# A change to a kernel

A Trainium2 kernel in raw Bass. Each change is traced through the code before it is run; then its result is given, and at the end why.

## The inputs

From the reference program:

~~~python
D_MODEL = 1024
BATCH = 1
SEQ = 1024
DEPTH = 1
DEC_BATCH = 1
DEC_SEQ = 512
PAST_LEN = 128
N_ATT_HEADS = 4
ATT_QK_DIM = 64
ATT_V_DIM = 2 * ATT_QK_DIM
ATT_QK_WIDTH = N_ATT_HEADS * 2 * ATT_QK_DIM
ATT_WIDTH = N_ATT_HEADS * ATT_V_DIM
Q_BLOCK = 128
REL_BUCKETS = 32
REL_MAX_DIST = 128
SSM_D_INNER = D_MODEL
SSM_HEAD_DIM = 64
SSM_HEADS = SSM_D_INNER // SSM_HEAD_DIM
SSM_GROUPS = 2
SSM_HEADS_PER_GROUP = SSM_HEADS // SSM_GROUPS
SSM_STATE = 64
SSM_CONV = 3
SSM_CHUNK = 128
CONV_CH = SSM_D_INNER + 2 * SSM_GROUPS * SSM_STATE
IN_WIDTH = 2 * ATT_QK_WIDTH + ATT_WIDTH + SSM_D_INNER + CONV_CH + 2 * SSM_HEADS
N_EXPERTS = 16
CAPACITY_FACTOR = 2
EXPERT_FF = D_MODEL
PLE_DIM = 256
EPS = 1e-6
kernel_name = 'hybrid_diffattn_ssd_ec_encoder'
~~~

The reference program's inputs, by name, type and shape:

~~~text
x_prompt: float32 [1, 1024, 1024]
x_sample: float32 [1, 512, 1024]
p_prompt: float32 [1, 1, 1024, 256]
p_sample: float32 [1, 1, 512, 256]
rel_bias: float32 [32, 8]
g_mix: float32 [1, 1024]
w_in: float32 [1, 1024, 3872]
conv_w: float32 [1, 3, 1280]
conv_b: float32 [1, 1280]
dt_bias: float32 [1, 2, 16]
a_log: float32 [1, 2, 16]
d_skip: float32 [1, 16]
g_ssm_norm: float32 [1, 1024]
lam_params: float32 [1, 4, 64]
g_subln: float32 [1, 128]
w_att_up: float32 [1, 512, 1024]
w_ssm_up: float32 [1, 1024, 1024]
w_gate: float32 [1, 1024, 2048]
b_gate: float32 [1, 2048]
w_out: float32 [1, 1024, 1024]
g_ffn: float32 [1, 1024]
w_router: float32 [1, 1024, 16]
w_exp_gate: float32 [1, 16, 1024, 1024]
w_exp_up: float32 [1, 16, 1024, 1024]
w_exp_down: float32 [1, 16, 1024, 1024]
w_ple_gate: float32 [1, 1024, 1024]
b_ple_gate: float32 [1, 1024]
w_ple_proj: float32 [1, 256, 1024]
g_final: float32 [1024]
~~~

## The kernel

This version passes the check below. Parts that the changes do not touch are left out, as marked.

~~~python
import math
from contextlib import ExitStack
import concourse.bass as bass
from concourse import mybir
from concourse.alu_op_type import AluOpType as ALU
F32 = mybir.dt.float32
F32R = mybir.dt.float32r
U32 = mybir.dt.uint32
ACT = mybir.ActivationFunctionType
X = mybir.AxisListType.X
P = 128
D = 1024
# ... lines 13 to 15 left out
TT = T // P
# ... lines 17 to 21 left out
SH, SP_, SG, SN = 16, 64, 2, 64
# ... lines 23 to 34 left out
    def __init__(self, eng, sem, base=0):
        self.eng, self.sem, self.base, self.n = eng, sem, base, 0
# ... lines 37 to 48 left out
    def sem(name):
        used.append(nc.alloc_semaphore(prefix + name))
        return used[-1]
# ... lines 52 to 70 left out
def turn_and_split(nc, rows, gain_row, ident, u_hi, u_lo, w_in, table, one_hot, w_raw, w_hi, w_lo, line):
# ... lines 72 to 77 left out
    with ExitStack() as ctx:
        sb = lambda n, s, d=F32: ctx.enter_context(nc.sbuf_tensor("nu_" + n, s, d))
        sem = stage_semaphores(nc, ctx, "nu_")
# ... lines 81 to 94 left out
        def _(pool):
            pool.dma_start(gain[:], gain_row.to_broadcast([P, W])).then_inc(consts_in, 16)
# ... lines 97 to 108 left out
        def _(act):
            def squares(n):
# ... lines 111 to 116 left out
                act.activation(root[:, s:s + 1], ssq[:, s:s + 1], ACT.Sqrt, bias=eps[:, 0:1], scale=1.0 / W).then_inc(rooted, 1)
# ... lines 118 to 120 left out
            for n in range(TT):
# ... lines 122 to 128 left out
                if n == LINE_COPY:
                    act.wait_ge(line_made, LINE // BLK)
                    act.activation(line, ps_line[:].rearrange("p b c -> p (b c)"), ACT.Copy, scale=-1.0).then_inc(line_copied, 1)
# ... lines 132 to 175 left out
def project(nc, u_hi, u_lo, w_in, w_raw, w_hi, w_lo, line, ident, qkT_d, v_d, zgT_d, xbcT_d, dt_d, line_d, w_gate, gate_tiles, gw_raw, gw_hi, gw_lo):
# ... lines 177 to 196 left out
    with ExitStack() as ctx:
        sb = lambda n, s, d=F32: ctx.enter_context(nc.sbuf_tensor(n, s, d))
        sem = stage_semaphores(nc, ctx, "pj_")
# ... lines 200 to 209 left out
        def _(sp):
# ... lines 211 to 216 left out
            sp.dma_start(line_d, line.unsqueeze(1).to_broadcast([MAPS, REP, LINE])).then_inc(line_out, 16)
# ... lines 218 to 340 left out
def convolve(nc, u_hi, u_lo, w_gate, gate_tiles, w_raw, w_hi, w_lo, gst, g_out, xbcT_d, taps_d, ident, xb_d, bcT_d, g_d, dt_d, dt_bias, a_log, tri_d, decay_d, wgt, etot):
# ... lines 342 to 350 left out
    NC, H = TT, SH
    SERIES = [1.0 / n for n in (17, 15, 13, 11, 9, 7, 5, 3)]
    PREP = 3 + 5 + len(SERIES) - 1 + 5
    with ExitStack() as ctx:
        sb = lambda n, s, d=F32: ctx.enter_context(nc.sbuf_tensor("cv_" + n, s, d))
        sem = stage_semaphores(nc, ctx, "cv_")
# ... lines 357 to 359 left out
        tri, ones = sb("tri", [P, 4, P]), sb("ones", [P, P])
        dtb, alog, amp = sb("dtb", [P, 2 * H]), sb("alog", [P, 2 * H]), sb("amp", [P, 2 * H])
        dtr, mag, ex, num, sq, acc, dts, a_, acs, be, rest = (sb(n, [P, NC, 2 * H]) for n in ("dtr", "mag", "ex", "num", "sq", "acc", "dts", "a", "acs", "be", "rest"))
# ... lines 363 to 371 left out
        ones_set, parts_out = sem("ones_set"), sem("parts_out")
# ... lines 373 to 375 left out
        sums = lambda b: ps[:, 0, b * BLK:b * BLK + NC * 2 * H].rearrange("p (c h) -> p c h", c=NC)
# ... lines 377 to 388 left out
        def _(dve):
# ... lines 390 to 408 left out
            dve.memset(ones[:], 1.0).then_inc(ones_set, 1)
            dve.wait_ge(consts_in, 64)
            p = Chain(dve, prep)
            every = lambda t: t[:].unsqueeze(1).to_broadcast([P, NC, 2 * H])
# ... lines 413 to 447 left out
        def _(act):
# ... lines 449 to 456 left out
            act.activation(ex[:], mag[:], ACT.Exp, scale=-1.0).then_inc(prep_exp, 1)
# ... lines 458 to 493 left out
        def _(pe):
            for n in range(STEPS):
# ... lines 496 to 509 left out
                if n == 2:
                    pe.wait_ge(ones_set, 1)
                    pe.wait_ge(prep, PREP - 1)
                    for b, w in ((ACUM, (0, 1)), (REST, (2, 3))):
                        for d in range(2):
                            last = pe.matmul(sums(b)[:, :, d * H:(d + 1) * H], tri[:, w[d]], a_[:, :, d * H:(d + 1) * H], start=True, stop=True)
                        last.then_inc(sums_done, 1)
                    pe.matmul(sums(TOT), ones[:], a_[:], start=True, stop=True).then_inc(sums_done, 1)
# ... lines 518 to 543 left out
        def _(sp):
# ... lines 545 to 549 left out
            for out, src in ((dtr[:], dt_d.rearrange("(c p) h -> p c h", p=P)), (dtb[:], dt_bias.to_broadcast([P, 2 * H])), (alog[:], a_log.to_broadcast([P, 2 * H])), (tri[:], tri_d)):
# ... lines 551 to 575 left out
def finish_gates(nc, u_hi, u_lo, w_gate, gate_tiles, w_raw, w_hi, w_lo, gst, g_out, g_d, qkT_d, line_d, lam_params, raw, q_hi, q_lo, k_hi, k_lo, bias0, lam):
    BW = 2 * T1 - P
    w_view = w_gate.rearrange("(k p) c -> p k c", p=P)
    FIRST = len(gate_tiles) // 2
    UNITS = [(i, col, blk) for i, col in enumerate(gate_tiles) if i >= FIRST for blk in range(NB)]
    NG = len(UNITS)
    DONE = FIRST * NB // 2
    PIECES = [(t, b) for b in range(NB) for t in range(2)]
    PIECE_AT = {4 + i: i for i in range(len(PIECES))}
    with ExitStack() as ctx:
        sb = lambda n, s, d=F32: ctx.enter_context(nc.sbuf_tensor("fg_" + n, s, d))
        sem = stage_semaphores(nc, ctx, "fg_")
# ... lines 588 to 595 left out
        def _(sp):
            def load_w(t):
                sp.wait_ge(w_split, t - FIRST - 1)
                sp.dma_start(w_raw[:, t % 2], w_view[:, :, gate_tiles[t] * P:(gate_tiles[t] + 1) * P]).then_inc(w_landed[t % 2], 16)
            sp.dma_start(lp[:], lam_params.to_broadcast([P, 4, QK])).then_inc(lam_in, 16)
            sp.dma_start(raw[:, 0], qkT_d[0]).then_inc(qk_landed, 16)
            sp.dma_start(raw[:, 1], qkT_d[HEADS]).then_inc(qk_landed, 16)
            for n, (i, col, blk) in enumerate(UNITS):
                if blk == 0 and i + 2 < 2 * FIRST:
# ... lines 605 to 613 left out
        def _(act):
            def split_hi(t):
                act.wait_ge(w_landed[t % 2], 16 * ((t - FIRST) // 2)) if t > FIRST + 1 else None
                act.wait_ge(g_full, NB * (t - FIRST - 1))
                act.activation(w_hi[:, t % 2], w_raw[:, t % 2], ACT.Copy).then_inc(w_hi_done, 1)
            act.preload_act_table(ACT.Exp)
            for n, (i, _, blk) in enumerate(UNITS):
                if n == 0:
                    act.activation(w_hi[:, 1], w_raw[:, 1], ACT.Copy).then_inc(w_hi_done, 1)
                elif blk == 0 and i + 1 < 2 * FIRST:
# ... lines 624 to 627 left out
                if n in PIECE_AT:
# ... lines 629 to 631 left out
                    act.activation((q_hi, k_hi)[t][:, 0, toks], raw[:, t, toks], ACT.Copy, scale=1.0 if t else -QK ** -0.5).then_inc(qk_hi, 1)
# ... lines 633 to 636 left out
        def _(dve):
            def split_lo(t):
                dve.wait_ge(w_hi_done, t - FIRST)
                dve.tensor_tensor(w_lo[:, t % 2], w_raw[:, t % 2], w_hi[:, t % 2].bitcast(F32), ALU.subtract).then_inc(w_split, 1)
            split_lo(FIRST + 1)
# ... lines 642 to 648 left out
            for n, (i, _, blk) in enumerate(UNITS):
                if n and blk == 0 and i + 1 < 2 * FIRST:
# ... lines 651 to 660 left out
        def _(pe):
            for n, (i, _, blk) in enumerate(UNITS):
                s, toks = n % 2, slice(blk * BLK, (blk + 1) * BLK)
                if i > FIRST:
                    pe.wait_ge(w_hi_done, i - FIRST)
# ... lines 666 to 668 left out
                for j, (w, u, k) in enumerate(terms):
                    if j == 2 * KT and i > FIRST:
                        pe.wait_ge(w_split, i - FIRST)
                    last = pe.matmul(ps_g[:, s], w[:, i % 2, k], u[:, k, toks], start=j == 0, stop=j == len(terms) - 1)
                last.then_inc(g_full, 1)
def attend(nc, qkT_d, v_d, line_d, ident, raw, q_hi, q_lo, k_hi, k_lo, bias0, lam, o_ssq, o_d, g_out):
# ... lines 675 to 684 left out
    with ExitStack() as ctx:
        sb = lambda n, s, d=F32: ctx.enter_context(nc.sbuf_tensor("at_" + n, s, d))
        sem = stage_semaphores(nc, ctx, "at_")
# ... lines 688 to 691 left out
        S = sb("S", [P, 2, 2, T1])
# ... lines 693 to 754 left out
        def _(act):
            act.preload_act_table(ACT.Exp)
            for k in range(STEPS):
                if k in pieces_at:
# ... lines 759 to 765 left out
                    act.activation((q_hi, k_hi)[t][:, hs, toks], raw[:, t, toks], ACT.Copy, scale=1.0 if t else -QK ** -0.5).then_inc(hi_split, 1)
                if k < NU:
                    L = UNITS[k][3]
                    for m in range(2):
                        act.wait_ge(least, 2 * k + m + 1)
                        act.activation(S[:, k % 2, m, 0:L], S[:, k % 2, m, 0:L], ACT.Exp, bias=low[:, k % 2, m:m + 1], scale=-1.0, accum_out=tot[:, k % 2, m:m + 1]).then_inc(exped, 1)
# ... lines 772 to 778 left out
                if k >= LATE:
# ... lines 780 to 788 left out
                    act.activation(squares[:, j % GROUP], ps_o[:, j % 2, 0:P], ACT.Square, scale=whole, accum_out=o_ssq[:, tile, head:head + 1])
                    act.activation(o[:, head % 2, g0 // P + b], ps_o[:, j % 2, 0:P], ACT.Copy, scale=whole).then_inc(o_copied, 1)
# ... lines 791 to 818 left out
        @block.tensor
        def _(pe):
            for k in range(NU + 3):
                if k < NU:
                    head, g0, b, L = UNITS[k]
                    hs, q0 = head % 2, g0 + b * P
                    if k % PER == 0 and head:
                        pe.wait_ge(lo_split, NP * head)
                    if k:
                        pe.wait_ge(least, 2 * k)
                    for c in range(L // BLK):
                        keys = slice(g0 + c * BLK, g0 + (c + 1) * BLK)
                        for i, (q, kk) in enumerate(((q_hi, k_hi), (q_hi, k_lo), (q_lo, k_hi))):
                            for m in range(2):
                                rows = slice(QK * m, QK * (m + 1))
                                last = pe.matmul(ps_s[:, m, c * BLK:(c + 1) * BLK], q[rows, hs, q0:q0 + P], kk[rows, hs, keys], start=i == 0, stop=i == 2)
                    last.then_inc(sc_full, 1)
                if 2 <= k < NU + 2:
                    j = k - 2
                    L = UNITS[j][3]
                    pe.wait_ge(mixed, j + 1)
                    if j == 0:
                        pe.wait_ge(consts_in, 16)
                    if j:
                        pe.wait_ge(aT_done, j)
                    for c in range(L // P):
                        last = pe.transpose(ps_t[:, c * P:(c + 1) * P], a[:, j % 2, c * P:(c + 1) * P], idn[:])
                    last.then_inc(turned, 1)
                if k >= 3:
                    j = k - 3
                    head, g0, b, L = UNITS[j]
                    pe.wait_ge(aT_done, j + 1)
                    if j % PER == 0:
                        pe.wait_ge(v_landed[head % 2], 16 * (head // 2 + 1))
                    if j >= 2:
                        pe.wait_ge(o_copied, j - 1)
                    for c in range(L // P):
                        last = pe.matmul(ps_o[:, j % 2, 0:P], aT[:, j % 2, c * P:(c + 1) * P], v[:, head % 2, g0 // P + c], start=c == 0, stop=c == L // P - 1)
                    last.then_inc(pv_full, 1)
def triangles():
    import numpy as np
    r, c = np.arange(P)[:, None], np.arange(P)[None, :]
    return np.stack([r <= c, r >= c, r > c, r < c], axis=1).astype(np.float32)
def scan_ssm(nc, xb_d, bcT_d, wgt, etot, zgT_d, d_skip, tri_d, ident, decay_d, yT_d, y_kept, var):
    NC, H, HQ, HG = TT, SH, 4, SH // SG
    QUADS = H // HQ
    XR = 4
    NG = H * SP_ // SG
    BT, CT = D // P, D // P + 1
    FAR = 1.0e30
    BOTH = 2 * H + 4
    FIRST, LAST = (0, TT1), (TT1 - 1, TT - 1)
    KEPT = BLK // P
    STORED = NC - KEPT
    chunk_at = lambda n: NC - 1 - n
    with ExitStack() as ctx:
        sb = lambda n, s, d=F32: ctx.enter_context(nc.sbuf_tensor("sc_" + n, s, d))
        sem = stage_semaphores(nc, ctx, "sc_")
        tri, ones, idn, idr = sb("tri", [P, 4, P]), sb("ones", [P, P]), sb("idn", [P, P]), sb("idr", [P, P], F32R)
        far, pick = sb("far", [P, 2, P], F32R), sb("pick", [P, H])
        dsk = sb("dsk", [P, H])
        x_in = sb("x_in", [P, XR, D + P])
        wide = sb("wide", [P, 2, H, P])
        prev, step_ = sb("prev", [P, NC, D]), sb("step_", [P, D])
        bT, C2 = sb("bT", [SN, 2, SG, P]), sb("C2", [P, 2, SG, P])
        mov, bst = sb("mov", [P, 2, H * P], F32R), sb("bst", [P, NC, 2, P], F32R)
        sel_raw, sel, dskI = sb("sel_raw", [P, P]), sb("sel", [P, P], F32R), sb("dskI", [P, H, P])
        E, Eb, ea = sb("E", [P, QUADS, HQ, P]), sb("Eb", [P, 2, HQ, P]), sb("ea", [P, 2, HQ, P])
        cbs = sb("cbs", [P, 2, SG, P])
        y, zg, y2 = sb("y", [P, 2, KT, P]), sb("zg", [P, 2, KT, P]), sb("y2", [P, 2, KT, P])
        y2s = sb("y2s", [P, 2, P])
        y24, y22 = sb("y24", [P, 4, P]), sb("y22", [P, 2, P])
        ps = ctx.enter_context(nc.psum_tensor("sc_ps", [P, 8, BLK], F32))
        consts_in, ones_set, far_made, idr_made = sem("consts_in"), sem("ones_set"), sem("far_made"), sem("idr_made")
        picked, laid, bst_in, skip_made, sel_in = sem("picked"), sem("laid"), sem("bst_in"), sem("skip_made"), sem("sel_in")
        x_landed = [sem("x_landed%d" % r) for r in range(XR)]
        spread, st_full, kept, carry_step = sem("spread"), sem("st_full"), sem("kept"), sem("carry_step")
        bc_in, mv_in, z_in = ([sem(n + "0"), sem(n + "1")] for n in ("bc_in", "mv_in", "z_in"))
        cb_full, cb_copied, scaled = sem("cb_full"), sem("cb_copied"), sem("scaled")
        seg_full, exped, added, m_ready, y_full = sem("seg_full"), sem("exped"), sem("added"), sem("m_ready"), sem("y_full")
# ... lines 899 to 905 stand in the diff
        flat = lambda t: t.rearrange("p h i -> p (h i)")
        y_of = lambda n: y[:, n % 2] if n < STORED else y_kept[:, :, chunk_at(n) * P:(chunk_at(n) + 1) * P]
        side = lambda d: slice(d * SN, (d + 1) * SN)
        a_hi_d, a_lo_d, b_hi_d, b_lo_d = (decay_d[i] for i in range(4))
        def carry(eng, chain, d, c, to):
            rate = etot[side(d), c, d * H:(d + 1) * H].unsqueeze(2).to_broadcast([SN, H, SP_])
            chain.step(eng.tensor_tensor(heads(step_[side(d)]), heads(prev[side(d), c]), rate, ALU.mult))
            chain.step(eng.tensor_tensor(prev[side(d), to], prev[side(d), to], step_[side(d)], ALU.add))
        copies = lambda c: (c not in LAST) + (c not in FIRST)
        kept_all = lambda c: sum(copies(m) for m in range(c + 1))
        kept_f = lambda c: kept_all(c - 1) + (c not in LAST)
        carried_f = [c for c in range(NC) if c not in FIRST and c not in LAST]
        carried_b = [c for c in reversed(range(NC)) if c not in FIRST and c not in LAST]
        @block.sync
        def _(sp):
            sp.dma_start(x_in[:, 0], xb_d[0][:, 0:D + P]).then_inc(x_landed[0], 16)
            for out, src in ((idn[:], ident), (dsk[:], d_skip.to_broadcast([P, H])), (tri[:], tri_d)):
                sp.dma_start(out, src).then_inc(consts_in, 16)
            for c in range(1, XR):
                sp.dma_start(x_in[:, c], xb_d[c][:, 0:D + P]).then_inc(x_landed[c], 16)
            for a, b in ((0, 2 * H), (BOTH, P)):
                sp.dma_start(sel_raw[a:b], tri_d[0:1, 2].to_broadcast([b - a, P])).then_inc(sel_in, 16)
            for d, (row, side_of) in enumerate(((SN - 1, 1), (SN, 0))):
                at = 2 * H + 2 * d
                sp.dma_start(sel_raw[at:at + 2], tri_d[row:row + 1, side_of].to_broadcast([2, P])).then_inc(sel_in, 16)
            for c in range(XR, NC):
                sp.wait_ge(st_full, c - XR + 1)
                sp.dma_start(x_in[:, c % XR], xb_d[c][:, 0:D + P]).then_inc(x_landed[c % XR], 16)
                if c == XR:
                    sp.wait_ge(laid, 1)
                    for d in range(2):
                        for i, part in enumerate((b_hi_d, b_lo_d)):
                            row = SN * d + i * H
                            sp.dma_start(bst[row:row + H, :, d].bitcast(F32), part[:, d * H:(d + 1) * H].rearrange("c h j -> h c j")).then_inc(bst_in, 16)
            for n in range(NC):
                c, s = chunk_at(n), n % 2
                if n >= XR:
                    sp.wait_ge(y_full, 2 * (n - XR) + 2)
                    sp.dma_start(x_in[:, c % XR, 0:D], xb_d[c][:, 0:D]).then_inc(x_landed[c % XR], 16)
                if n >= 2:
                    sp.wait_ge(cb_full, n - 1)
                    sp.wait_ge(scaled, QUADS * (n - 1))
                toks = slice(c * P, (c + 1) * P)
                sp.dma_start(bT[:, s], bcT_d[BT][:, toks].rearrange("(g n) j -> n g j", g=SG)).then_inc(bc_in[s], 16)
                for d in range(2):
                    sp.dma_start(C2[side(d), s], bcT_d[CT][:, toks].rearrange("(g n) i -> n g i", g=SG)).then_inc(bc_in[s], 16)
                if n >= 2:
                    sp.wait_ge(seg_full, 3 * QUADS * (n - 1))
                else:
                    sp.wait_ge(laid, n + 1)
                for i, part in enumerate((a_hi_d, a_lo_d)):
                    for d, row in ((0, 2 * H + i), (1, 2 * H + 2 + i), (1, SN + 2 * H + i)):
                        sp.dma_start(mov[row:row + 1, s].bitcast(F32), part[c, d * H:(d + 1) * H].rearrange("h i -> (h i)").unsqueeze(0)).then_inc(mv_in[s], 16)
                if n >= 2:
                    sp.wait_ge(y_read, 2 * (n - 1))
                if 2 <= n < STORED + 2:
                    before = chunk_at(n - 2)
                    sp.dma_start(yT_d[:, :, before * P:(before + 1) * P], y[:, s]).then_inc(y_out[s], 16)
                sp.dma_start(zg[:, s], zgT_d[:, :, toks]).then_inc(z_in[s], 16)
            for done in y_out:
# ... lines 966 to 976 stand in the diff
                dve.wait_ge(x_landed[r], 16 * (chunk // XR + 1))
                if chunk >= 2:
                    dve.wait_ge(st_full, chunk - 1)
                xw = flat(wide[:, s])
                for d in range(2):
                    w = wgt[:, chunk, d * H:(d + 1) * H].unsqueeze(2).to_broadcast([P, H, SP_])
                    last = dve.tensor_tensor(heads(xw[:, d * D:(d + 1) * D]), heads(x_in[:, r, 0:D]), w, ALU.mult)
                last.then_inc(spread, 1)
            weigh(0)
            dve.wait_ge(consts_in, 48)
            for d in range(2):
                at = d * SN
                last = dve.tensor_tensor(pick[at:at + 2 * H], idn[at:at + 2 * H, at:at + H], idn[at:at + 2 * H, at + H:at + 2 * H], ALU.add)
            last.then_inc(picked, 1)
            weigh(1)
            for d in range(2):
                last = dve.tensor_scalar(far[:, d], tri[:, d], -1.0, FAR, ALU.add, ALU.mult)
            last.then_inc(far_made, 1)
            def carry_on(chunk):
                if chunk in carried_f:
                    dve.wait_ge(kept, kept_f(chunk))
                    carry(dve, r, 0, chunk, chunk + 1)
            for chunk in range(2, NC):
                weigh(chunk)
                carry_on(chunk - 2)
            carry_on(NC - 2)
            dve.wait_ge(kept, kept_all(NC - 1))
            def scale_c(n, q):
                s, k = n % 2, QUADS * n + q
                if q == 0:
                    dve.wait_ge(bc_in[s], 48 * (n // 2 + 1))
                    dve.wait_ge(*(y_full, 2 * n - 2) if n >= 2 else (st_full, NC - 1 + n))
                dve.wait_ge(exped, 3 * k + 3)
                hs = slice(q * HQ, (q + 1) * HQ)
                dve.tensor_tensor(wide[:, s, hs], ea[:, k % 2], C2[:, s, q // 2].unsqueeze(1).to_broadcast([P, HQ, P]), ALU.mult).then_inc(scaled, 1)
            def decays_times_cb(n, q):
                k = QUADS * n + q
                dve.wait_ge(exped, 3 * k + 2)
                dve.tensor_tensor(flat(E[:, q]), flat(E[:, q]), flat(Eb[:, k % 2]), ALU.add).then_inc(added, 1)
                if q == 0:
                    dve.wait_ge(cb_copied, n + 1)
                dve.wait_ge(added, k + 1)
                dve.tensor_tensor(E[:, q], E[:, q], cbs[:, n % 2, q // 2].unsqueeze(1).to_broadcast([P, HQ, P]), ALU.mult).then_inc(m_ready, 1)
            def gate(n, g):
                s, u = n % 2, 2 * n + g
                dve.wait_ge(y_full, u + 1)
                if g == 0:
                    dve.wait_ge(z_in[s], 16 * (n // 2 + 1))
                    if 2 <= n < STORED:
                        dve.wait_ge(y_out[s], 16 * (n // 2))
                        dve.wait_ge(squared, n - 1)
                tiles = slice(g * KT // 2, (g + 1) * KT // 2)
                dve.tensor_tensor(y_of(n)[:, tiles], ps[:, S_Y + u % 2].rearrange("p (h i) -> p h i", i=P), zg[:, s, tiles], ALU.mult).then_inc(y_read, 1)
            def read_squares(n):
                dve.wait_ge(ss_full, n + 1)
                dve.tensor_scalar(var[:, chunk_at(n) * P:(chunk_at(n) + 1) * P], ps[:, S_CB, SG * P:(SG + 1) * P], 1.0 / D, EPS, ALU.mult, ALU.add).then_inc(ss_read, 1)
            for n in range(NC):
                decays_times_cb(n, 0)
                scale_c(n, 0)
                if n:
                    gate(n - 1, 1)
                decays_times_cb(n, 1)
                scale_c(n, 1)
                c = chunk_at(n)
                if c in carried_b:
                    carry(dve, r, 1, c, c - 1)
                decays_times_cb(n, 2)
                scale_c(n, 2)
                gate(n, 0)
                decays_times_cb(n, 3)
                scale_c(n, 3)
                if n >= 2:
                    read_squares(n - 2)
            gate(NC - 1, 1)
            read_squares(NC - 2)
# ... lines 1052 to 1057 stand in the diff
                t.step(pool.tensor_tensor(y24[:], y2[:, n % 2, 0:4], y2[:, n % 2, 4:8], ALU.add))
                t.step(pool.tensor_tensor(y22[:], y24[:, 0:2], y24[:, 2:4], ALU.add))
                if n >= 2:
                    pool.wait_ge(ss_full, n - 1)
                pool.tensor_tensor(y2s[:, n % 2], y22[:, 0], y22[:, 1], ALU.add).then_inc(added_up, 1)
                pool.wait_ge(added_up, n + 1)
# ... lines 1064 to 1078 stand in the diff
                    last = act.activation(mov[rows, s].rearrange("p (h i) -> p h i", i=P), pick[rows].unsqueeze(2).to_broadcast([2 * H, H, P]), ACT.Copy)
                last.then_inc(laid, 1)
            def lay_sides():
                act.wait_ge(consts_in, 48)
                act.activation(idr[:], idn[:], ACT.Copy).then_inc(idr_made, 1)
                act.wait_ge(sel_in, 64)
                act.activation(sel[:], sel_raw[:], ACT.Copy).then_inc(skip_made, 1)
            def scale_skip(h0, h1):
                for h in range(h0, h1):
                    last = act.activation(dskI[:, h], idn[:], ACT.Copy, scale=dsk[:, h:h + 1])
                last.then_inc(skip_made, 1)
            for c in range(NC):
                act.wait_ge(st_full, c + 1)
                at = S_STATE + 2 * (c % 2)
                if c not in LAST:
# ... lines 1094 to 1108 stand in the diff
                if n:
                    act.wait_ge(y_full, 2 * (n - 1) + q // 2 + 1)
                act.activation(flat(E[:, q]), ps[:, 2 * (k % 2)], ACT.Exp).then_inc(exped, 1)
                act.wait_ge(seg_full, 3 * k + 2)
                if k >= 2:
                    act.wait_ge(added, k - 1)
                act.activation(flat(Eb[:, k % 2]), ps[:, 2 * (k % 2) + 1], ACT.Exp).then_inc(exped, 1)
                act.wait_ge(seg_full, 3 * k + 3)
                if k >= 2:
                    act.wait_ge(scaled, k - 1)
                act.activation(flat(ea[:, k % 2]), ps[:, S_EA], ACT.Exp).then_inc(exped, 1)
            def copy_cb(n):
                act.wait_ge(cb_full, n + 1)
                if n >= 2:
                    act.wait_ge(m_ready, QUADS * (n - 1))
                act.activation(cbs[:, n % 2].rearrange("p g i -> p (g i)"), ps[:, S_CB, 0:SG * P], ACT.Copy).then_inc(cb_copied, 1)
            def square(n):
                act.wait_ge(y_read, 2 * n + 2)
                if n >= 2:
                    act.wait_ge(added_up, n - 1)
                act.activation(y2[:, n % 2], y_of(n), ACT.Square).then_inc(squared, 1)
            copy_cb(0)
            for n in range(NC):
                for q in range(QUADS):
                    decays(n, q)
                    if q == 1 and n + 1 < NC:
                        copy_cb(n + 1)
                    if q == 2 and n:
                        square(n - 1)
            square(NC - 1)
        @block.tensor
        def _(pe):
            for c in range(NC):
                pe.wait_ge(spread, c + 1)
                if c >= 2:
                    pe.wait_ge(kept, kept_all(c - 2))
                xw = flat(wide[:, c % 2])
                for g in range(SG):
                    for d in range(2):
                        last = pe.matmul(ps[side(d), S_STATE + 2 * (c % 2) + g], x_in[:, c % XR, D + g * SN:D + (g + 1) * SN], xw[:, d * D + g * NG:d * D + (g + 1) * NG], start=True, stop=True)
                last.then_inc(st_full, 1)
            def c_times_b(n):
                s = n % 2
                pe.wait_ge(bc_in[s], 48 * (n // 2 + 1))
                if n:
                    pe.wait_ge(cb_copied, n)
                else:
                    pe.wait_ge(kept, kept_all(NC - 1))
                if n >= 4:
                    pe.wait_ge(ss_read, n - 3)
                for g in range(SG):
                    last = pe.matmul(ps[:, S_CB, g * P:(g + 1) * P], bT[:, s, g], C2[0:SN, s, g], start=True, stop=True)
                last.then_inc(cb_full, 1)
            def segments(n, q):
                k = QUADS * n + q
                s = n % 2
                if q == 0:
                    pe.wait_ge(mv_in[s], 96 * (n // 2 + 1))
                if k >= 2:
                    pe.wait_ge(exped, 3 * k - 4)
                cols = slice(q * HQ * P, (q + 1) * HQ * P)
                for d in range(2):
                    pe.matmul(ps[:, 2 * (k % 2) + d], bst[:, chunk_at(n), d], mov[:, s, cols], start=True, stop=False)
                    pe.matmul(ps[:, 2 * (k % 2) + d], idr[:], far[:, d].unsqueeze(1).to_broadcast([P, HQ, P]), start=False, stop=True).then_inc(seg_full, 1)
                if k:
                    pe.wait_ge(exped, 3 * k)
                pe.matmul(ps[:, S_EA], sel[:], mov[:, s, cols], start=True, stop=True).then_inc(seg_full, 1)
            def outputs(n, q):
                c, s, u = chunk_at(n), n % 2, 2 * n + q // 2
                if q == 0:
                    if n:
                        pe.wait_ge(carry_step, 2 * (len(carried_f) + sum(chunk_at(m) in carried_b for m in range(n))))
                    if n >= XR:
                        pe.wait_ge(x_landed[c % XR], 16 * (NC // XR + n // XR))
                if q % 2 == 0 and u >= 2:
                    pe.wait_ge(y_read, u - 1)
                pe.wait_ge(scaled, QUADS * n + q + 1)
                pe.wait_ge(m_ready, QUADS * n + q + 1)
                for h in range(HQ * q, HQ * (q + 1), 2):
                    for i in range(3):
                        for m in (h, h + 1):
                            cols = slice(m * SP_, (m + 1) * SP_)
                            dst = ps[side(m % 2), S_Y + u % 2, (m // 2) % 4 * P:((m // 2) % 4 + 1) * P]
                            rows, cast = ((x_in[:, c % XR, cols], dskI[:, m]), (prev[:, c, cols], wide[:, s, m]), (x_in[:, c % XR, cols], E[:, q, m % HQ]))[i]
                            last = pe.matmul(dst, rows, cast, start=i == 0, stop=i == 2)
                if q % 2:
                    last.then_inc(y_full, 1)
            def sum_squares(n):
                pe.wait_ge(added_up, n + 1)
                pe.wait_ge(cb_copied, min(n + 4, NC))
                if n:
                    pe.wait_ge(ss_read, n)
                last = pe.matmul(ps[:, S_CB, SG * P:(SG + 1) * P], ones[:], y2s[:, n % 2], start=True, stop=True)
                last.then_inc(ss_full, 1)
            pe.wait_ge(far_made, 1)
            pe.wait_ge(idr_made, 1)
            pe.wait_ge(bst_in, 64)
            pe.wait_ge(skip_made, 5)
            c_times_b(0)
# ... lines 1208 to 1213 stand in the diff
                    if q < 2:
                        segments(n, q + 2)
                    elif n + 1 < NC:
                        segments(n + 1, q - 2)
                    if q == 0 and n + 1 < NC:
                        c_times_b(n + 1)
                    if q == 2 and n >= 2:
                        sum_squares(n - 2)
            sum_squares(NC - 2)
            sum_squares(NC - 1)
def merge_branches(nc, g_d, o_rows, o_ssq, g_subln, ident, yT_d, rate, g_ssm_norm, w_att_up, w_ssm_up, b_gate, m_hi_d, m_lo_d, o_hi, o_lo, y_hi, y_lo, y_raw, w_out, out_done):
    KO = VW // P
    KW = KO + KT
    M = D // P
    UNITS = [(blk, tile) for blk in range(NB) for tile in range(M)]
    NU = len(UNITS)
    SLOTS = 3
    TPB = BLK // P
    O_TURNS = {3: 0, 4: 1, 5: 2, 6: 3}
    TURNS = {2: (0, 1), 3: (2,), 4: (3,), 5: (4,), 6: (5,), 7: (6, 7)}
    with ExitStack() as ctx:
        sb = lambda n, s, d=F32: ctx.enter_context(nc.sbuf_tensor("mg_" + n, s, d))
        sem = stage_semaphores(nc, ctx, "mg_")
        w_raw = sb("w_raw", [P, 2, KW, P])
        w_hi, w_lo = sb("w_hi", [P, 2, KW, P], F32R), sb("w_lo", [P, 2, KW, P], F32R)
        bg = sb("bg", [P, M, 2])
        gain = sb("gain", [P, KT])
        g_raw, gates, prods = sb("g_raw", [P, 2, 2, BLK]), sb("gates", [P, 2, 2, BLK]), sb("prods", [P, 2, 2, BLK])
        mh, ml = sb("mh", [P, 2, BLK], F32R), sb("ml", [P, 2, BLK], F32R)
        idn, o_gain, xn = sb("idn", [P, P]), sb("o_gain", [P, 1]), sb("xn", [P, VW])
        normed_at = lambda t: prods[:, t % 2, t // 2] if t < TPB else xn[:]
        o_var, o_rstd, o_fix = (sb(n, [P, TT * HEADS]) for n in ("o_var", "o_rstd", "o_fix"))
        spare = gates[:].rearrange("p a b t -> p (a b t)")
        rooted_rate, fix = spare[:, 0:T], spare[:, T:T + BLK]
        first = lambda b: rooted_rate[:, b * BLK:(b + 1) * BLK]
        rates = lambda b: rate[:, b * BLK:(b + 1) * BLK]
        ps = ctx.enter_context(nc.psum_tensor("mg_ps", [P, SLOTS, 2, BLK], F32))
        ps_t = ctx.enter_context(nc.psum_tensor("mg_ps_t", [P, 2, KO, P], F32))
        o_landed = [sem("o_landed%d" % b) for b in range(NB)]
        idn_in, o_step, o_rooted = sem("idn_in"), sem("o_step"), sem("o_rooted")
        o_normed, o_turned, o_hi_done, o_lo_done = (sem(n) for n in ("o_normed", "o_turned", "o_hi_done", "o_lo_done"))
        y_landed, consts_in, y_hi_done, y_lo_done = sem("y_landed"), sem("consts_in"), sem("y_hi_done"), sem("y_lo_done")
        logged, rooted, newton = sem("logged"), sem("rooted"), sem("newton")
        w_landed, g_landed = [sem("w_landed0"), sem("w_landed1")], [sem("g_landed0"), sem("g_landed1")]
        w_hi_done, w_split, full = sem("w_hi_done"), sem("w_split"), sem("full")
        gated, scaled, multiplied, summed, hi_done, lo_done = (sem(n) for n in ("gated", "scaled", "multiplied", "summed", "hi_done", "lo_done"))
        next_in, gain_in = sem("next_in"), sem("gain_in")
        w_out_half = w_out.rearrange("(k p) (c n) -> c p k n", p=P, n=BLK)
        block = open_block(nc, ctx)
        @block.sync
        def _(sp):
            def load_o(blk):
                for t in range(blk * TPB, (blk + 1) * TPB):
                    sp.dma_start(o_lo[:, :, t * P:(t + 1) * P].bitcast(F32), o_rows[t].rearrange("p (k c) -> p k c", c=P)).then_inc(o_landed[blk], 16)
            sp.dma_start(idn[:], ident).then_inc(idn_in, 16)
            sp.dma_start(o_gain[:], g_subln.rearrange("a c -> c a")).then_inc(idn_in, 16)
            for n, (blk, tile) in enumerate(UNITS):
                s = n % 2
                cols = slice(tile * P, (tile + 1) * P)
                if n == 1:
                    load_o(0)
                if n in (4, M + 3):
                    load_o(n // M + 1)
                if n >= 2:
                    sp.wait_ge(w_split, n - 1)
                for w, k0, k1 in ((w_att_up, 0, KO), (w_ssm_up, KO, KW)):
                    sp.dma_start(w_raw[:, s, k0:k1], w.rearrange("(k p) c -> p k c", p=P)[:, :, cols]).then_inc(w_landed[s], 16)
                if n >= 2:
                    sp.wait_ge(gated, n - 1)
                sp.dma_start(g_raw[:, s], g_d[:, tile, blk].rearrange("j p t -> p j t")).then_inc(g_landed[s], 16)
        @block.gpsimd
        def _(pool):
            def load_y(blk):
                pool.dma_start(y_raw[:], yT_d[:, :, blk * BLK:(blk + 1) * BLK]).then_inc(y_landed, 16)
            def load_next():
                pool.wait_ge(y_lo_done, KT * NB)
                pool.dma_start(y_raw[:], w_out_half[0]).then_inc(y_landed, 16)
                pool.wait_ge(full, M * (NB - 1))
                for done in out_done:
                    pool.wait_ge(done, 32 * M // 2)
# ... lines 1294 to 1310 left out
        def _(act):
# ... lines 1312 to 1316 left out
            def turn_y(blk, k):
# ... lines 1318 to 1321 left out
                act.activation(y_hi[:, blk % 2, k], y_raw[:, k], ACT.Copy, scale=gain[:, k:k + 1] if blk < NB else 1.0).then_inc(y_hi_done, 1)
# ... lines 1323 to 1336 left out
            def o_hi_part(t):
                act.wait_ge(o_turned, t + 1)
                act.activation(o_hi[:, :, t * P:(t + 1) * P], ps_t[:, t % 2], ACT.Copy, scale=o_gain[:, 0:1]).then_inc(o_hi_done, 1)
# ... lines 1340 to 1345 left out
            act.activation(o_rstd[:], o_rstd[:], ACT.Exp, scale=-0.5).then_inc(o_rooted, 1)
# ... lines 1347 to 1355 left out
            act.activation(rooted_rate, rooted_rate, ACT.Exp, scale=-0.5).then_inc(rooted, 1)
# ... lines 1357 to 1371 left out
        def _(dve):
# ... lines 1373 to 1399 left out
            def normalise_o(t):
                if t % TPB == 0:
                    dve.wait_ge(o_landed[t // TPB], 16 * TPB)
                rate = o_rstd[:, t * HEADS:(t + 1) * HEADS].unsqueeze(2).to_broadcast([P, HEADS, VD])
# ... lines 1404 to 1489 left out
def project_out(nc, m_hi_d, m_lo_d, x, w_out, w_raw, m_slots, w_hi, w_lo, g_ffn, w_router, ident, logits, h_d, u2_d, m_stored):
    HB = D // BLK
    with ExitStack() as ctx:
        sb = lambda n, s, d=F32: ctx.enter_context(nc.sbuf_tensor("ou_" + n, s, d))
        sem = stage_semaphores(nc, ctx, "ou_")
# ... lines 1495 to 1510 left out
        def _(sp):
# ... lines 1512 to 1516 left out
            sp.dma_start(gain[:], g_ffn.to_broadcast([P, D])).then_inc(consts_in, 16)
# ... lines 1518 to 1545 left out
        def _(act):
# ... lines 1547 to 1551 left out
            with act.Fori(0, TT // 2) as it:
                for s in range(2):
# ... lines 1554 to 1556 left out
                    act.activation(root[:, s:s + 1], ssq[:, s:s + 1], ACT.Sqrt, bias=eps[:, 0:1], scale=1.0 / D).then_inc(rooted, 1)
# ... lines 1558 to 1642 left out
def choose_tokens(nc, logits, token_ids, slot_numbers, ident, index, gate, pT, w_ple_proj, ple_d, w_ple_gate, wg_hi, wg_lo0):
# ... lines 1644 to 1646 left out
    BOTH = SIDE + NE
    KP, HB = PLE // P, D // BLK
    HALVES = [(t, c) for t in range(TT) for c in range(HB)]
    with ExitStack() as ctx:
        sb = lambda n, s, d=F32: ctx.enter_context(nc.sbuf_tensor("ch_" + n, s, d))
        sem = stage_semaphores(nc, ctx, "ch_")
# ... lines 1653 to 1655 left out
        left, struck, zeros, count = (sb(n, [BOTH, T1]) for n in ("left", "struck", "zeros", "count"))
# ... lines 1657 to 1677 left out
        wide = lambda t: t[:].unsqueeze(2).to_broadcast([P, TT, NE])
        @block.sync
        def _(sp):
            for out, src in ((idn[:], ident), (ids[:], token_ids), (slots[:], slot_numbers.to_broadcast([P, P]))):
# ... lines 1682 to 1729 left out
        def _(dve):
# ... lines 1731 to 1740 left out
            dve.memset(zeros[:], 0.0)
# ... lines 1742 to 1755 left out
            c.step(dve.tensor_tensor_scan(count[:], struck[:], zeros[:], 0.0, ALU.add, ALU.add))
# ... lines 1757 to 1760 left out
            def one_hot(s, n):
                dve.wait_ge(picked, n + 1)
                at = 0
                for t0, t1, cap in groups:
                    expert = bass.ds(n + SIDE, 1) if t0 else bass.ds(n, 1)
                    size = (t1 - t0) * cap
                    ins = dve.tensor_tensor(hot[:, s, at:at + size].rearrange("p (t c) -> p t c", c=cap), place[:, 0:t1 - t0, expert].to_broadcast([P, t1 - t0, cap]), slots[:, 0:cap].unsqueeze(1).to_broadcast([P, t1 - t0, cap]), ALU.is_equal)
# ... lines 1768 to 1814 left out
def run_experts(nc, u2_d, index, gate, w_exp_gate, w_exp_up, w_exp_down, ident, h_d):
# ... lines 1816 to 1822 left out
    with ExitStack() as ctx:
        sb = lambda n, s, d=F32: ctx.enter_context(nc.sbuf_tensor("ex_" + n, s, d))
        sem = stage_semaphores(nc, ctx, "ex_")
# ... lines 1826 to 1882 left out
        def _(act):
# ... lines 1884 to 1897 left out
            with act.Fori(0, NE) as e:
                for j in range(UNITS):
# ... lines 1900 to 1906 left out
                    if j in (2 * Q + 1, 2 * Q + 3):
                        act.wait_ge(unit_done, UNITS * e + (j + 1 + CUT))
                        act.wait_ge(idx_out_ready, e + 1)
                        act.activation(y_low[:, (j - 2 * Q) // 2], ps_d[C2:2 * C2, 1], ACT.Copy, scale=gate_now[C2:2 * C2, 1:2]).then_inc(low_read, 1)
# ... lines 1911 to 2034 left out
def embed_and_norm(nc, h_d, ple_d, w_hi, w_lo0, w_ple_gate, b_ple_gate, g_final, ident, y_tiles):
    HB = D // BLK
    RING, ROWS = 4, 3
    with ExitStack() as ctx:
        sb = lambda n, s, d=F32: ctx.enter_context(nc.sbuf_tensor("fi_" + n, s, d))
        sem = stage_semaphores(nc, ctx, "fi_")
# ... lines 2041 to 2058 left out
        def _(sp):
# ... lines 2060 to 2068 left out
            sp.dma_start(bias[:], b_ple_gate.to_broadcast([P, D])).then_inc(consts_in, 16)
            load(1)
            sp.dma_start(gain[:], g_final.to_broadcast([P, D])).then_inc(consts_in, 16)
# ... lines 2072 to 2195 left out
def encoder_layer(nc, x, p, table, g_mix, w_in, taps, dt_bias, a_log, d_skip, g_ssm_norm, lam_params, g_subln, w_att_up, w_ssm_up, w_gate, b_gate, w_out, g_ffn, w_router, w_exp_gate, w_exp_up, w_exp_down, w_ple_gate, b_ple_gate, w_ple_proj, g_final, ident, tri, one_hot, token_ids, slot_numbers, y_prompt, y_sample):
# ... lines 2197 to 2209 left out
    o_ssq = o_sums.enter_context(nc.sbuf_tensor("o_ssq", [P, TT, HEADS], F32, side="right"))
    with nc.sbuf_tensor("wgt", [P, TT, 2 * SH], F32) as wgt, nc.sbuf_tensor("etot", [P, TT, 2 * SH], F32) as etot, ExitStack() as first_head:
        with nc.sbuf_tensor("u_hi", [P, KT, T], F32R) as u_hi_now, nc.sbuf_tensor("u_lo", [P, KT, T], F32R) as u_lo_now:
            gate_tiles = sorted(range(2 * KT), key=lambda c: c % KT >= KT // 2)
            with ExitStack() as gate_weights:
# ... lines 2215 to 2223 left out
                far = lambda n, s, d=F32: first_head.enter_context(nc.sbuf_tensor(n, s, d, side="right"))
# ... lines 2225 to 2232 left out
        half_raw = o_sums.enter_context(nc.sbuf_tensor("half_raw", [P, KT, BLK], F32, side="right"))
        rate = o_sums.enter_context(nc.sbuf_tensor("rate", [P, T], F32, side="right"))
# ... lines 2235 to 2261 left out
    both = lambda a, b, width: np.concatenate([np.asarray(inputs[a]).reshape(-1, width), np.asarray(inputs[b]).reshape(-1, width)]).reshape(TT, P, width)
# ... lines 2263 to 2284 left out
~~~

## The check

Each version is built for the chip and then run in the instruction-level simulator with its race detector on. The run must end, and the outputs must be finite and agree with the reference within bounds. A version can fail by a data race, a semaphore race, a deadlock, NaN or inf, wrong values, a read of memory that it has not written, or a refusal by the build. The simulator fills memory that was never written with NaN and refuses most reads of bytes that still belong to an earlier tile.

## Change 1, to the kernel above

~~~diff
--- before.py
+++ after.py
@@ -899,7 +899,7 @@
         y_read, y_out, squared, ss_full, ss_read = sem("y_read"), [sem("y_out0"), sem("y_out1")], sem("squared"), sem("ss_full"), sem("ss_read")
         added_up = sem("added_up")
         tree = sem("tree")
-        zeroed = sem("zeroed")
+        zeroed, prev_set = sem("zeroed"), sem("prev_set")
         block = open_block(nc, ctx)
         S_STATE, S_EA, S_CB, S_Y = 4, 4, 5, 6
         heads = lambda t: t.rearrange("p (h e) -> p h e", e=SP_)
@@ -966,11 +966,7 @@
                 sp.wait_ge(done, 16 * STORED // 2)
         @block.vector
         def _(dve):
-            dve.memset(ones[:], 1.0)
-            for d, zeros in ((0, FIRST), (1, LAST)):
-                for c in zeros:
-                    last = dve.memset(prev[side(d), c], 0.0)
-            last.then_inc(ones_set, 1)
+            dve.memset(ones[:], 1.0).then_inc(ones_set, 1)
             r = Chain(dve, carry_step)
             def weigh(chunk):
                 r, s = chunk % XR, chunk % 2
@@ -1052,6 +1048,13 @@
             read_squares(NC - 1)
         @block.gpsimd
         def _(pool):
+            pool.memset(bst[:].rearrange("p c d j -> p (c d j)").bitcast(F32), 0.0).then_inc(zeroed, 1)
+            pool.memset(mov[:].rearrange("p s i -> p (s i)").bitcast(F32), 0.0).then_inc(zeroed, 1)
+            pool.wait_ge(zeroed, 2)
+            for d, zeros in ((0, FIRST), (1, LAST)):
+                for c in zeros:
+                    pool.memset(prev[side(d), c], 0.0).then_inc(prev_set, 1)
+            pool.wait_ge(prev_set, 4)
             t = Chain(pool, tree)
             for n in range(NC):
                 pool.wait_ge(squared, n + 1)
@@ -1064,15 +1067,14 @@
         @block.scalar
         def _(act):
             act.preload_act_table(ACT.Exp)
-            act.wait_ge(ones_set, 1)
-            act.activation(bst[:].rearrange("p c d j -> p (c d j)"), ones[:, 0:1].to_broadcast([P, NC * 2 * P]), ACT.Copy, scale=0.0).then_inc(zeroed, 1)
-            act.activation(mov[:].rearrange("p s i -> p (s i)"), ones[:, 0:1].to_broadcast([P, 2 * H * P]), ACT.Copy, scale=0.0).then_inc(zeroed, 1)
             def lay_rates():
-                act.wait_ge(zeroed, 2)
+                act.wait_ge(ones_set, 1)
+                act.wait_ge(zeroed, 1)
                 for d in range(2):
                     at = d * SN + 2 * H
                     act.activation(bst[at:at + 2, :, d], ones[at:at + 2].unsqueeze(1).to_broadcast([2, NC, P]), ACT.Copy)
             def lay_heads(s):
+                act.wait_ge(zeroed, 2)
                 act.wait_ge(picked, 1)
                 for d in range(2):
                     rows = slice(d * SN, d * SN + 2 * H)
@@ -1094,15 +1096,14 @@
                     act.activation(prev[side(0), c + 1], ps[side(0), at:at + 2].rearrange("p b e -> p (b e)"), ACT.Copy).then_inc(kept, 1)
                 if c not in FIRST:
                     act.activation(prev[side(1), c - 1], ps[side(1), at:at + 2].rearrange("p b e -> p (b e)"), ACT.Copy).then_inc(kept, 1)
-                if c == 0:
+                if c == 1:
                     lay_rates()
-                    lay_heads(0)
-                if c == 1:
-                    lay_heads(1)
-                if c == 2:
+                if c in (2, 4):
+                    lay_heads(c // 2 - 1)
+                if c == 5:
                     lay_sides()
-                if 3 <= c < 7:
-                    scale_skip(4 * (c - 3), 4 * (c - 2))
+                if 6 <= c < 10:
+                    scale_skip(4 * (c - 6), 4 * (c - 5))
             def decays(n, q):
                 k = QUADS * n + q
                 act.wait_ge(seg_full, 3 * k + 1)
@@ -1208,6 +1209,7 @@
             segments(0, 0)
             segments(0, 1)
             pe.wait_ge(carry_step, 2 * len(carried_f))
+            pe.wait_ge(prev_set, 4)
             for n in range(NC):
                 for q in range(QUADS):
                     outputs(n, q)
~~~

### Trace

1. Hunks in order.
 - Declarations: `prev_set` joins `zeroed`, so one more semaphore.
 - DVE: the four `prev` zeroing memsets go. `ones_set` now rides on the `ones` memset.
 - Pool: memsets of all of `bst` (zeroed 1) and `mov` (zeroed 2), a wait on 2, then four memsets of `prev` (prev_set 1 to 4) and a wait on 4.
 - ACT head: two zeroing activations and `wait_ge(ones_set, 1)` go. `lay_rates` waits on ones_set 1 and zeroed 1, `lay_heads` on zeroed 2.
 - ACT loop: lay_rates moves to c=1, lay_heads(0) and (1) to c=2 and 4, lay_sides to c=5, scale_skip to c=6..9.
 - PE: `wait_ge(prev_set, 4)` before the output loop.

2. Sizes. T is derived in omitted lines. The inputs give 1024 + 512 tokens, so T=1536, TT=12 and TT1=8 are the natural values, and KEPT=4, STORED=8 fit them. Then FIRST=(0,8), LAST=(7,11).

3. Pool operands. `bst` flattens to 12·2·128 = 3072 contiguous elements and `mov` to 2·16·128 = 4096. Both are F32R viewed as F32, both 4 bytes. `prev[side(d), c]` is 64 partitions from 0 or 64 by 1024 F32. All are SBUF, and memset is among the operations the Trainium skill lists for GPSIMD. Is it illegal to write an F32R tensor through an F32 view? The existing DMAs already write `bst[...].bitcast(F32)` and `mov[...].bitcast(F32)`, which PE then reads as F32R. That shows the view builds for DMA. For a compute engine's memset the Trainium skill does not say. Zero is the same bit pattern in either type, so the value is safe; a small build risk remains.

4. Who touches the zeroed `prev` slots? Pool writes side 0 of chunks 0 and 8, and side 1 of chunks 7 and 11. ACT writes `prev[side(0), c + 1]` only when c is not 7 or 11, so never chunk 8, and c+1 is never 0. It writes `prev[side(1), c - 1]` only when c is not 0 or 8, so never 7 and never 11. Forward carry takes c outside both sets, reading c in {1..6, 9, 10} and writing {2..7, 10, 11} on side 0. Backward carry reads the same c on side 1 and writes {0..5, 8, 9}. No overlap with Pool, so DVE and ACT need no order with it.

5. The remaining reader is PE: `(prev[:, c, cols], wide[:, s, m])` in `outputs`, on all 128 partitions. n=0 reads chunk 11, whose side 1 is Pool's. `outputs` is called only inside the loop after `pe.wait_ge(prev_set, 4)`. Four memsets each add 1, so 4 is reached only when all have finished. The wait removed on DVE's side is replaced by this line.

6. `bst`: memset, then three later accesses. `lay_rates` writes rows 32:34 and 96:98 after zeroed 1. Could the second memset's increment satisfy that wait first? An instruction completes only when all eight cores are done, and each Q7 is strict FIFO, so the mov memset cannot complete while a core still owes its share of the bst one. Value 1 therefore means bst is finished.

7. The DMAs to `bst` rows 0:32 and 64:96 come after `sp.wait_ge(laid, 1)`. `laid` 1 is from lay_heads(0), which waited on zeroed 2, so memset precedes DMA. Their rows are disjoint from those of lay_rates.

8. lay_rates has no increment: is PE's read of `bst` ordered after it? PE waits on `skip_made, 5`, reached by lay_sides at c=5 plus four scale_skip calls at c=6..9. Those follow lay_rates (c=1) on ACT's strict FIFO queue. The zero rows come through zeroed, laid and `bst_in` 64.

9. `mov`: lay_heads(0) and (1) wait on zeroed 2. SP's row DMAs to slot n wait on `laid, n + 1`, hence follow both the memset and that slot's lay. PE waits on `mv_in[s]` 96, six DMAs of 16. The whole chain is present for both slots.

10. `ones`: lay_rates waits on ones_set 1, now placed on the very memset that writes it. PE's late use in `sum_squares` sits behind `spread`, which DVE increments after that memset. The moved wait loses nothing, since lay_heads reads `pick`, covered by `picked`.

11. Deadlock: laid 1 now needs ACT at c=2, so st_full 3. SP stops at c=4 on it, after issuing x chunk 4. Does st_full 3 need anything SP has yet to issue? PE c=2 needs spread 3, DVE weigh(2) needs `x_landed[2]`, sent in the 1..3 loop, and st_full 1. kept_all(0)=1 comes from ACT c=0. `picked` needs consts_in 48, sent early. No cycle.

12. Laid 2 needs ACT c=4 and st_full 5. Chunk 4's load is issued before SP's laid wait. SP reaches n=1 only after loading c=11, which waits on st_full 8; that implies PE c=7 passed kept_all(5), so ACT already copied c=5 and laid 2 is past.

13. lay_sides at c=5 needs consts_in 48 and sel_in 64, both issued by SP before the c=4 load. scale_skip covers heads 0:4, 4:8, 8:12, 12:16 at c=6, 7, 8, 9. The ACT loop runs to 11 and needs nothing that PE does after that wait, so skip_made reaches 1+4=5 and PE's wait is met. `dskI`, `sel` and `idr` are complete by then.

14. Pool's neighbours: its own wait on zeroed 2 depends on nothing outside Pool, and prev_set 4 likewise; then the tree starts and waits on `squared`. Memsets touch neither `y24` nor `y22`. `open_block` is left out, so the boundary with the preceding stage is not visible; merge_branches and turn_and_split also have Pool routines starting at once with SBUF writes, which points to no special dependence.

15. Weighing: no overlap unordered, no unmet count, no unwritten read. The riskiest new access is PE's read of Pool-written `prev`, closed by `pe.wait_ge(prev_set, 4)`. The residual doubt is the build's attitude to an F32-view memset of F32R data feeding matmuls. A pass is forecast.

Verdict before the run: it passes the check (chance of passing: 86 in 100).

### Result

The version passed the check. It also gave the right result on a Trainium2 chip.

## Why change 1 passed

A near version failed with a data race:

~~~text
RaceCondition: Serialization hazard (Pool instruction with Q7 core 4 writing SBUF partitions 64-79 then Pool instruction with Q7 core 0 writing SBUF partitions 64-79): the earlier instruction is Pool instruction #89 and engine Pool is only synchronized with Pool instructions through #87 when the current instruction issues; two Q7 cores both reading, or both writing, the same 16 SBUF partitions at the same time can corrupt data and hang the Pool engine (seen on trn2 hardware). Make the Pool engine wait for the earlier instruction's completion before it issues the current one.
Earlier instruction:
[cut]
~~~

From that version to this one:

~~~diff
--- before.py
+++ after.py
@@ -1051,7 +1051,9 @@
             pool.memset(bst[:].rearrange("p c d j -> p (c d j)").bitcast(F32), 0.0).then_inc(zeroed, 1)
             pool.memset(mov[:].rearrange("p s i -> p (s i)").bitcast(F32), 0.0).then_inc(zeroed, 1)
+            pool.wait_ge(zeroed, 2)
             for d, zeros in ((0, FIRST), (1, LAST)):
                 for c in zeros:
                     pool.memset(prev[side(d), c], 0.0).then_inc(prev_set, 1)
+            pool.wait_ge(prev_set, 4)
             t = Chain(pool, tree)
             for n in range(NC):
~~~

The easiest place to break was inside Pool's own new sequence. The memsets of `bst` and `mov` start at partition 0 and cover 128, so core 4 writes partitions 64-79. `prev[side(1), c]` starts at partition 64; cores are counted from the operand's start, so core 0 writes 64-79 there. The bytes differ, but two cores on the same 16 partitions is the hazard named in the message. The Trainium skill's GPSIMD page says that consecutive Pool instructions are not a barrier between Q7 cores; the rule on two writers comes from the message.

The line that keeps it right is `pool.wait_ge(zeroed, 2)`: both wide memsets are finished before any `prev` memset issues. The near version lacked it, and its message reports core 4 then core 0 writing partitions 64-79. The pair is likely the `mov` memset and the first `prev[side(1), c]` memset, since the message as printed names no operand.

The near version also lacked `pool.wait_ge(prev_set, 4)`. By the printed lines, `squared` already comes after PE's `pe.wait_ge(prev_set, 4)`, through `y_full` and `y_read`, so the second wait looks redundant on Pool; a version without it alone was not run.

The trace in hindsight. The forecast was right. The trace never tested the place that nearly fails. Step 14 weighed Pool's wait only for deadlock ("depends on nothing outside Pool"), though it is what separates cores 4 and 0 on partitions 64-79.

Step 15 is false in "The riskiest new access is PE's read": the near version broke at Pool's own writes.

Step 14 is unsupported in "merge_branches and turn_and_split also have Pool routines starting at once with SBUF writes": for `merge_branches` the printed lines only define `load_y` and `load_next`; their calls are left out.

Step 2's sizes rested on left-out lines. Step 5 closes PE's read, but it is false in "The wait removed on DVE's side": on DVE the diff removes the four memsets and moves the `ones_set` increment, and it removes no wait there. The counts in steps 4, 8, 9, 11 and 12 recompute. The result settles step 3's doubt about the F32 view.

To carry over. When memsets move to Pool, compare the start partitions of consecutive Pool operands: if different cores then reach the same 16 partitions, a completion wait must stand between them, even when the buffers are different.
